# A change to a kernel

A Trainium2 kernel in raw Bass. Each change is traced through the code before it is run; then its result is given, and at the end why.

## The inputs

From the reference program:

~~~python
D_MODEL = 1024
BATCH = 1
SEQ = 256
DEPTH = 2
HEAD_DIM = 64
MLA_HEADS = 8
MLA_Q_RANK = 256
MLA_KV_RANK = 128
MLA_NOPE = 64
MLA_ROPE = 32
MLA_V = 64
DSA_HEADS = 4
IDX_HEADS = 8
IDX_DIM = 32
DSA_TOPK_MAX = 256
DIL_CONFIGS = ((128, 1), (512, 4), (2048, 16))
DIL_HEADS = 4
MIX_WIDTH = (MLA_HEADS + DSA_HEADS + DIL_HEADS) * HEAD_DIM
ROPE_THETA = 500000.0
ROT_HEAD_DIMS = HEAD_DIM // 4
ROT_IDX_DIMS = IDX_DIM // 4
Q_BLOCK = 128
N_GROUPS = 4
EXPERTS_PER_GROUP = 8
TOP_K_IN_GROUP = 2
EXPERT_HIDDEN = 256
DEEPNORM_ALPHA = (2.0 * DEPTH) ** 0.25
DEEPNORM_BETA = (8.0 * DEPTH) ** -0.25
LN_EPS = 1e-5
RMS_EPS = 1e-6
NEG_INF = -1e30
IN_SPLITS = (MLA_Q_RANK, MLA_KV_RANK, MLA_ROPE,
             DSA_HEADS * HEAD_DIM, HEAD_DIM, HEAD_DIM,
             IDX_HEADS * IDX_DIM, IDX_DIM, IDX_HEADS,
             3 * len(DIL_CONFIGS) * DIL_HEADS * HEAD_DIM)
IN_COLS = sum(IN_SPLITS)
GRID_W = 64
CTX_LEN = 256
N_MIXERS = 3
D_FF = 4 * D_MODEL
GLA_HEADS = 4
def setup_inputs(seed=0):
    out = dict(first_inputs(seed))
    for name, value in second_inputs(seed + 1).items():
        if name != "x":
            out[name + "_2"] = value
    return out
def setup_inputs(seed=0):
    import zlib
    import numpy as np
    out = dict(_drawn_inputs(seed))
    spreads = {}
    factors = {'mla_q_norm': 8.0,
     'mla_kv_norm': 8.0,
     'router_group_b': 8.0,
     'router_expert_b': 7.84,
     'gla_b_a2_2': 5.053,
     'gla_norm_2': 23.309,
     'ssd_conv_b_2': 8.0,
     'ssd_d_2': 8.0,
     'ssd_norm_2': 27.277}
    for name, (base, spread) in spreads.items():
        noise = np.random.default_rng([zlib.crc32(name.encode()), seed]).standard_normal(out[name].shape)
        drawn = base * np.exp(spread * noise) if base else spread * noise
        out[name] = __import__('jax').numpy.asarray(drawn.astype(out[name].dtype))
    for name, factor in factors.items():
        out[name] = (out[name] * factor).astype(out[name].dtype)
    return out
~~~

## The kernel

This version passes the check below. Parts that the changes do not touch are left out, as marked.

~~~python
import math
from contextlib import ExitStack
import numpy as np
import concourse.bass as bass
from concourse import mybir
F32 = mybir.dt.float32
F32R = mybir.dt.float32r
I32 = mybir.dt.int32
ALU = mybir.AluOpType
ACT = mybir.ActivationFunctionType
AX = mybir.AxisListType.X
P = 128
D = 1024
KT = D // P
SEQ = 256
# ... lines 16 to 27 left out
CHUNK = 512
# ... lines 29 to 32 left out
QUADS, MQ, PAIR = 12, 8, 256
PAIRS = QUADS // 2
STEPS_E = [(0, None), (1, 8), (2, None), (3, 9), (4, None), (5, 10), (6, 11), (7, None)]
TURN_OF = {q: n for n, q in enumerate(q for step in STEPS_E for q in step if q is not None)}
GATHER_IN = {0: 4, 1: 1, 3: 2, 4: 5, 5: 3}
GATHERS = [0] + list(GATHER_IN.values())
MC_IOTA, MC_LT, MC_ONE, MC_E32, MC_OVR, MC_THR, MC_J, MC_PAIR, MC_PQ = 0, 256, 384, 512, 544, 576, 584, 600, 606
# ... lines 40 to 81 left out
class Ring:
# ... lines 83 to 89 left out
    def bank(self, key):
        return self.at[key][0]
    def claim(self, eng, key, l=0, step=0):
        b, i = self.at[key]
        eng.wait_ge(self.empty[b], l * self.uses[b] + (i + 1) + step)
    def filled(self, eng, key, l=0, step=0):
        b, i = self.at[key]
        eng.wait_ge(self.full[b], l * self.uses[b] + (i + 2) + step)
    def read(self, eng, key, l=0, step=0):
# ... lines 99 to 102 left out
    def read_done(self, ins, key):
        ins.then_inc(self.empty[self.at[key][0]], 1)
def plan_block1(full, empty):
# ... lines 106 to 129 left out
    for n, k in enumerate(keys):
# ... lines 131 to 137 left out
    for a, o in STEPS_E:
        r.plan(("gu", a), 4)
        if o is not None:
# ... lines 141 to 145 left out
        if o is not None:
            r.plan(("hT", o), 7)
        for n in range(2):
            r.plan(("d", a, n), (6 if o is None else 4) + n)
        if o is not None:
# ... lines 151 to 156 left out
def block1(nc, io, c, XA, W, WLO, next_landed, dram_ada):
    X = XA[:, 0:TT, :]
    with ExitStack() as ctx:
        place = [ctx]
        def sb(name, shape, dt=F32):
            return place[0].enter_context(nc.sbuf_tensor(name, shape, dt))
        def sem(name):
            return ctx.enter_context(nc.semaphore(name))
        ident, tab = c["ident"], c["tab"]
        bank = c["banks"]
# ... lines 167 to 175 left out
        M8 = sb("M8", [P, 8])
        DW = sb("DW", [P, 3, TT, 3, 4])
        RT = sb("RT", [P, 6, TT, NROUT])
        BN = sb("BN", [P, TT, 2, 6])
        MV = sb("MV", [P, TT, 2])
# ... lines 181 to 186 stand in the diff
        with ExitStack() as low:
            XTH = low.enter_context(nc.sbuf_tensor("XTH", [P, KT, SEQ], F32R))
            XTL = low.enter_context(nc.sbuf_tensor("XTL", [P, KT, SEQ], F32R))
        QT = sb("QT", [P, 2, 4, SEQ])
# ... lines 191 to 193 left out
        with ExitStack() as low:
            WDH0 = low.enter_context(nc.sbuf_tensor("WDH0", [P, KT, CHUNK], F32R))
# ... lines 196 to 205 left out
        with ExitStack() as low:
            WDH = [WDH0, low.enter_context(nc.sbuf_tensor("WDH1", [P, KT, CHUNK], F32R))]
        CQT = sb("CQT", [P, 3, SEQ])
        O = sb("O", [P, TT, D])
# ... lines 210 to 216 left out
        WC = sb("WC", [P, 4, 2, D])
# ... lines 218 to 226 left out
        SELG = sb("SELG", [P, TT, PAIR], F32R)
        DG = sb("DG", [P, 2, 2, TT, P])
        ranked = DG[:].rearrange("p a s t n -> p (a s t n)")[:, 0:5 * NEXP].rearrange("p (b e) -> p b e", e=NEXP)
        MS, MS2 = ranked[:, 0:2], ranked[:, 2:5]
# ... lines 231 to 238 stand in the diff
        empty = [sem(f"a_empty{b}") for b in range(8)]
        r = plan_block1(full, empty)
        w_in = [sem(f"a_dense_landed{s}") for s in range(2)]
# ... lines 242 to 264 left out
        hot_rdy = sem("a_hot_experts")
        slot_rdy, wsel_rdy = sem("a_slots"), sem("a_pair_weights")
        diag_rdy = sem("a_diagonals")
        ids_rdy = sem("a_overflow_ids")
# ... lines 269 to 274 stand in the diff
        arow = sem("a_ada_rows")
        ctx_in = sem("a_context_rows")
        vec_in, cond_rdy = sem("a_condition_vectors"), sem("a_condition_ready")
        arow_st, acol_in = sem("a_ada_rows_stored"), sem("a_ada_columns")
# ... lines 279 to 288 left out
        block = ctx.enter_context(nc.Block())
# ... lines 290 to 295 left out
        def chunk_src(l, n, half):
            if n < N_IN:
                c0, c1 = n * CHUNK, min(IN_COLS, (n + 1) * CHUNK)
# ... lines 299 to 307 left out
            n0 = (n - MIX0) * CHUNK
            src = io["w_o"].rearrange("l (k p) n -> l p k n", p=P)[bass.ds(l, 1), :, 4 * half:4 * half + 4, n0:n0 + CHUNK]
            return one(src), WD[:, n % 2, 4 * half:4 * half + 4, :]
        def width(n):
            return min(CHUNK, IN_COLS - n * CHUNK)
# ... lines 313 to 315 left out
        def _(sp):
            for s in full + empty + used + [combined]:
                sp.sem_inc(s, 1)
            sp.sem_inc(start, 1)
            with sp.Fori(0, DEPTH, 1) as l:
                for n in range(MIX0):
                    if n >= 2:
                        r.filled(sp, last_use[n - 2], l)
                    else:
                        sp.wait_ge(used[0], l * QUADS + 1)
# ... lines 326 to 330 left out
                for u in range(12):
                    for half in range(2):
                        r.filled(sp, free[2 * u + half] if u < 3 else ("ada", u - 3), l)
                        sp.dma_start(ada_half(u, half), one(ada_src[bass.ds(l, 1), :, 4 * half:4 * half + 4, u * CHUNK:(u + 1) * CHUNK])
# ... lines 335 to 341 left out
                def load(q, k):
                    sp.wait_ge(used[k], l * QUADS + (TURN_OF[q] + 1))
                    if q == 0:
                        sp.nop(nofuse=True)
# ... lines 346 to 352 left out
                sp.nop(nofuse=True)
                load(0, 0)
                for q in range(1, MQ):
                    for k in range(3):
                        load(q, k)
            sp.wait_ge(used[0], DEPTH * QUADS + 1)
            for n, key in enumerate(list(after)[0:SLOTS]):
                for half in range(2):
                    sp.dma_start(W[:, n, 4 * half:4 * half + 4, 0:after[key].width],
                                 after[key].src[:, 4 * half:4 * half + 4, :]).then_inc(next_landed[n], 16)
        @block.gpsimd
        def _(pool):
# ... lines 365 to 371 stand in the diff
            pool.dma_start(XA[:, 2:4, :], io["ctx_2"][0].rearrange("(t p) n -> p t n", p=P)).then_inc(ctx_in, 16)
            with pool.Fori(0, DEPTH, 1) as l:
                lay = bass.ds(l, 1)
# ... lines 375 to 380 stand in the diff
                                   io["ada_b_2"].rearrange("l (n j x) -> l j n x", j=4, x=P)[lay, j].partition_broadcast(2).rearrange("p o n x -> p (o n) x")
                                   ).then_inc(abias_in, 16)
                pool.dma_start(GN[:, 0:QR].unsqueeze(1), io["mla_q_norm"][lay, :].partition_broadcast(P)).then_inc(consts_in, 16)
                pool.dma_start(GN[:, QR:QR + KVR].unsqueeze(1), io["mla_kv_norm"][lay, :].partition_broadcast(P)).then_inc(consts_in, 16)
# ... lines 385 to 392 left out
                for n, name in enumerate(("ln1_g", "ln1_b")):
                    pool.dma_start(LN[:, n, :].unsqueeze(1), io[name][lay, :].partition_broadcast(P)).then_inc(ln_in, 16)
                pool.wait_ge(arow, l + 1)
                pool.nop(nofuse=True)
# ... lines 397 to 400 left out
                pool.nop(nofuse=True)
# ... lines 402 to 408 left out
                for t in range(TT):
                    pool.wait_ge(xh_done, TT * l + t + 1)
                    pool.nop(nofuse=True)
                    last = nc.gpsimd.tensor_tensor(XL[:, t], X[:, t, :].rearrange("p (n k) -> p k n", k=KT), XH[:, t].bitcast(F32),
                                                   ALU.subtract)
                last.then_inc(xl_done, 1)
                pool.wait_ge(x_ready, 2 * TT * l + 2 * TT)
                pool.nop(nofuse=True)
                for n, name in enumerate(("ln2_g", "ln2_b")):
# ... lines 418 to 420 left out
        def _(pe):
            pe.wait_ge(start, 1)
            def turn(l, key, blocks, step=P):
                r.claim(pe, key, l)
                pe.nop(nofuse=True)
                for j, src in enumerate(blocks):
# ... lines 427 to 513 left out
            def project(l, n, t):
# ... lines 515 to 520 left out
                for k in range(KT):
                    if t == 0 and k % 2 == 0:
                        pe.wait_ge(u_lo, l * PER + 4 * (n - 1) + k // 2 + 1)
                        pe.nop(nofuse=True)
                    hi, lo = WDH[n % 2][:, k, 0:w], WDL[:, n % 2, k, 0:w]
                    for z, (x, a) in enumerate(((XTH, hi), (XTL, hi), (XTH, lo))):
# ... lines 527 to 532 left out
            def ranks(l):
# ... lines 534 to 536 left out
                pe.nop(nofuse=True)
                keep_busy(key, 4)
                pe.wait_ge(hot_rdy, l + 1)
                pe.nop(nofuse=True)
                before, ones = RC[:, MC_LT:MC_LT + P], RC[:, MC_ONE:MC_ONE + P]
# ... lines 542 to 544 left out
            def gather(l, j):
                if j == 0:
                    r.claim(pe, ("ga", 0, 0), l)
                    pe.nop(nofuse=True)
                    keep_busy(("ga", 0, 0), 4)
                pe.wait_ge(selg_rdy, l * PAIRS + (GATHERS.index(j) + 1))
                for half in range(4):
                    key = ("ga", j, half)
                    r.claim(pe, key, l)
                    for k in (2 * half, 2 * half + 1):
                        for t in range(TT):
                            for part, x in enumerate((XH, XL)):
# ... lines 557 to 560 left out
            def weights_landed(l, k, i):
                per = 64 if k == 2 else 128
                done = [q for q in TURN_OF if TURN_OF[q] <= TURN_OF[i]]
                pe.wait_ge(landed[k], l * (32 * MQ + per * (QUADS - MQ)) + sum(32 if q < MQ else per for q in done))
            def gate_up(l, a, o, between):
                quads = (a,) if o is None else (a, o)
# ... lines 567 to 569 left out
                for q in quads:
                    key = ("gu", q)
                    xg = XG[0 if q < MQ else 1]
                    for part in range(2):
# ... lines 574 to 581 left out
                        if part == 0:
                            last.then_inc(used[0], 1)
                            if between is not None and q == a:
# ... lines 585 to 588 left out
            def rows(l):
                for n in range(2):
# ... lines 591 to 593 left out
                    for s in range(2):
                        for t in range(TT):
                            c0 = (2 * s + t) * P
                            last = nc.tensor.matmul(bank[r.bank(key)][:, c0:c0 + P], RC[:, MC_ONE:MC_ONE + P],
                                                    DG[:, n, s, t, :], start=True, stop=True)
                    r.fill_done(last, key)
            def turn_hidden(l, i):
                r.read(pe, ("gu", i), l)
                turn(l, ("hT", i), [H[i // MQ][:, f, :] for f in range(2)])
            def down(l, i):
                r.read(pe, ("hT", i), l)
                weights_landed(l, 2, i)
                for n in range(2):
                    key = ("d", i, n)
                    r.claim(pe, key, l)
                    for f in range(2):
                        for g in range(4):
                            last = nc.tensor.matmul(bank[r.bank(key)][32 * g:32 * g + 32, :],
                                                    H[i // MQ][:, f, 32 * g:32 * g + 32],
                                                    WC[:, g, f, n * CHUNK:(n + 1) * CHUNK], start=(f == 0), stop=(f == 1))
                    r.fill_done(last, key)
                pe.drain().then_inc(used[2], 1)
            def combine(l, i):
                pe.wait_ge(swt_rdy, l * QUADS + (TURN_OF[i] + 1))
                for n in range(2):
                    r.read(pe, ("d", i, n), l)
                for t in range(TT):
                    for n in range(2):
# ... lines 622 to 629 stand in the diff
                    last.then_inc(combined, 1)
                else:
                    pe.drain().then_inc(combined, 1)
            with pe.Fori(0, DEPTH, 1) as l:
                for n in range(N_IN):
                    w = min(CHUNK, IN_COLS - n * CHUNK)
# ... lines 636 to 702 left out
                for n in range(2):
                    m = MIX0 + n
                    pe.wait_ge(w_in[m % 2], l * 16 * NCH + 32 * (m // 2) + 32)
                    for t in range(TT):
                        dense(l, ("mix", n, t), [XT[:, k, t * P:(t + 1) * P] for k in range(KT)],
                              [WD[:, m % 2, k, :] for k in range(KT)], CHUNK)
# ... lines 709 to 722 left out
                for a, o in STEPS_E:
# ... lines 724 to 727 left out
                    if o is not None:
# ... lines 729 to 739 left out
        def _(act):
            act.wait_ge(start, 1)
            def copy(l, key, dst, src, func=ACT.Copy):
                r.filled(act, key, l)
                r.read_done(nc.scalar.activation(dst, src, func), key)
# ... lines 745 to 775 left out
            with act.Fori(0, DEPTH, 1) as l:
# ... lines 777 to 780 left out
                for h in range(2):
                    nc.scalar.activation(XTH[:, 4 * h:4 * h + 4, :], XT[:, 4 * h:4 * h + 4, :], ACT.Copy).then_inc(xt_hi, 1)
                def high_weights(n):
                    act.wait_ge(w_in[n % 2], l * 16 * NCH + 32 * (n // 2) + 32)
                    act.nop(nofuse=True)
                    for q in range(4):
                        nc.scalar.activation(WDH[n % 2][:, 2 * q:2 * q + 2, 0:width(n)], WD[:, n % 2, 2 * q:2 * q + 2, 0:width(n)],
                                             ACT.Copy).then_inc(u_hi, 1)
# ... lines 789 to 802 left out
                for t in range(TT):
                    key = ("cT", t)
                    copy(l, key, CQT[:, :, t * P:(t + 1) * P], bank[r.bank(key)][:, 0:384].rearrange("p (k n) -> p k n", k=3))
                for n in range(2):
                    for t in range(TT):
                        key = ("q", n, t)
                        copy(l, key, QM[:, t, n * 384:(n + 1) * 384], bank[r.bank(key)][:, 0:384])
                for n in range(2):
                    for t in range(TT):
# ... lines 812 to 814 left out
                        nc.scalar.activation(KM[:, t, 4 * n:4 * n + 4, 0:NOPE], b[:, :, 0:NOPE], ACT.Copy)
                        r.read_done(nc.scalar.activation(
                            VM[:, t, 256 * n:256 * n + 256].rearrange("p (h d) -> p h d", h=4), b[:, :, NOPE:], ACT.Copy), key)
                for t in range(TT):
                    for h in range(2):
                        key = ("qiT", t, h)
                        copy(l, key, QIT[0:IDX_D, 4 * h:4 * h + 4, t * P:(t + 1) * P],
                             bank[r.bank(key)][0:IDX_D, :].rearrange("p (h n) -> p h n", h=4))
                copy(l, ("kiT",), KIT[:], bank[r.bank(("kiT",))][0:IDX_D, 0:SEQ])
                for t in range(TT):
                    n = (t + 1) * P
                    per = 4 if t == 0 else 2
                    for j in range(IDX_H // per):
                        key = ("rel", t, j)
                        copy(l, key, (REL0, REL)[t][:, j * per:(j + 1) * per, 0:n],
                             bank[r.bank(key)][:, 0:per * n].rearrange("p (h n) -> p h n", h=per), ACT.Relu)
                group_copies(l, 0)
                def weights_of(u):
                    n = (u % 2 + 1) * P
                    act.wait_ge(smax, l * 12 + (u + 1))
                    for h in range(4):
                        last = nc.scalar.activation(PR[:, u % 3, h, 0:n], PR[:, u % 3, h, 0:n], ACT.Exp,
                                                    bias=MX[:, u, h:h + 1], scale=1.0, accum_out=SM[:, u, h:h + 1])
                    last.then_inc(pexp, 1)
                weights_of(0)
                for u in range(12):
# ... lines 841 to 847 left out
                    if t == 0:
                        key = ("pT", u, 0)
                        copy(l, key, PT[:, 0, :, 0:P], bank[r.bank(key)][:, :].rearrange("p (h n) -> p h n", h=4))
                    else:
                        for j in range(2):
                            key = ("pT", u, j)
                            copy(l, key, PT[:, 1, 2 * j:2 * j + 2, :], bank[r.bank(key)][:, :].rearrange("p (h n) -> p h n", h=2))
# ... lines 855 to 860 left out
                def high_rows(l, t):
                    act.wait_ge(x_ready, 2 * TT * l + TT + t + 1)
                    nc.scalar.activation(XH[:, t], X[:, t, :].rearrange("p (n k) -> p k n", k=KT), ACT.Copy).then_inc(xh_done, 1)
# ... lines 864 to 875 left out
                for n, rdy in enumerate((slot_rdy, wsel_rdy)):
                    act.wait_ge(rdy, l + 1)
                    for s in range(2):
                        for t in range(TT):
                            by = SLOT[:, s, t:t + 1] if n == 0 else ST[:, 36 + 2 * s + t:37 + 2 * s + t]
                            last = nc.scalar.activation(DG[:, n, s, t, :], ident[:], ACT.Copy, scale=by)
                    last.then_inc(diag_rdy, 1)
                def overflow_load(q, k, ids, on):
                    act.wait_ge(used[k], l * QUADS + (TURN_OF[q] + 1))
                    act.nop(nofuse=True)
# ... lines 886 to 889 left out
                def silu(q):
                    key = ("gu", q)
                    r.filled(act, key, l)
                    nc.scalar.activation(SG[q // MQ][:], bank[r.bank(key)][:, 0:EH], ACT.Silu).then_inc(silu_rdy, 1)
                def turned(q):
# ... lines 895 to 901 stand in the diff
                            act.wait_ge(ids_rdy, l + 1)
                            act.nop(nofuse=True)
                        tiles = [4 * (o - MQ) + g for g in range(4)]
                        ids = [nc.scalar.value_load(OVI[0:1, j:j + 1], min_val=0, max_val=NEXP - 1) for j in tiles]
# ... lines 906 to 909 left out
                    if o is not None:
                        silu(o)
                    if a == 0:
                        for n in range(2):
                            key = ("row", n)
                            copy(l, key, ROW[:, 2 * n:2 * n + 2, :], bank[r.bank(key)][:, :].rearrange("p (s n) -> p s n", s=2))
                    turned(a)
                    if o is not None:
                        turned(o)
                    if o is not None:
                        overflow_load(o, 2, ids, on)
                    outputs(a)
                    if o is not None:
                        act.wait_ge(combined, l * QUADS + (TURN_OF[o] + 1))
# ... lines 924 to 930 left out
        def _(v):
            v.wait_ge(start, 1)
            TMP = [PR[:, 0, :, :].rearrange("p h n -> p (h n)"), PR[:, 1, :, :].rearrange("p h n -> p (h n)")]
            def rope(src, heads, half, f0):
# ... lines 935 to 940 left out
                v.nop(nofuse=True)
# ... lines 942 to 947 left out
                nc.vector.tensor_tensor(x1, tmp[0], tmp[1], ALU.subtract)
                return nc.vector.tensor_tensor(x2, tmp[2], tmp[3], ALU.add)
            def add_out(l, key, t, n):
                xs = X[:, t, n * CHUNK:(n + 1) * CHUNK]
                r.filled(v, key, l)
                r.read_done(nc.vector.scalar_tensor_tensor(xs, xs, ALPHA, bank[r.bank(key)][:, :], ALU.mult, ALU.add), key)
                v.drain()
                nc.vector.bn_stats(BN[:, t, n, :], xs)
            def layer_norm(l, nth, t):
# ... lines 957 to 961 left out
                v.nop(nofuse=True)
                nc.vector.scalar_tensor_tensor(X[:, t, :], X[:, t, :], MV[:, t, 0:1], LN[:, 0, :], ALU.subtract, ALU.mult)
                v.wait_ge(sq_out, 5 * l + 2 * nth + t + 1)
                v.nop(nofuse=True)
# ... lines 966 to 969 left out
            def soften(l, u):
# ... lines 971 to 977 left out
                for j in range(t + 1):
                    key = ("s", u, j)
                    r.filled(v, key, l)
                    r.read_done(nc.vector.scalar_tensor_tensor(
# ... lines 982 to 985 left out
                nc.vector.tensor_reduce(MX[:, u, :], PR[:, u % 3, :, 0:n], AX, ALU.max)
                v.drain()
                nc.vector.tensor_scalar(MX[:, u, :], MX[:, u, :], -1.0, None, ALU.mult).then_inc(smax, 1)
            def take_out(l, u):
# ... lines 990 to 993 left out
                if 2 <= g < 5:
                    return r.read_done(nc.vector.tensor_copy(OG[:, t, g - 2, :], src), key)
# ... lines 996 to 999 left out
                r.read_done(nc.vector.tensor_tensor(
                    O[:, t, c0:c0 + 256].rearrange("p (h d) -> p h d", h=4), src.rearrange("p (h d) -> p h d", h=4),
                    bc(ST[:, 24:28], 2, HD), ALU.mult), key)
            def gathered(l, j, half):
                key = ("ga", j, half)
                r.filled(v, key, l)
                r.read_done(nc.vector.tensor_copy(XG[j // 4][:, 2 * half:2 * half + 2, :],
                                                  bank[r.bank(key)][:, :].rearrange("p (k n) -> p k n", k=2)), key)
            def gather_selector(l, j):
                iota = RC[:, MC_IOTA:MC_IOTA + PAIR]
                for t in range(TT):
                    nc.vector.tensor_scalar(SELT[:, t, :], iota, SLOTP[:, j, t:t + 1], None, ALU.is_equal)
                v.drain()
                for t in range(TT):
                    last = nc.vector.scalar_tensor_tensor(SELG[:, t, :], iota, SLOTP[:, j, TT + t:TT + t + 1], SELT[:, t, :],
# ... lines 1015 to 1025 stand in the diff
                rank = bank[r.bank(key)][:, 0:TT * NEXP].rearrange("p (t e) -> p t e", t=TT)
                count = bank[r.bank(key)][:, TT * NEXP:(TT + 1) * NEXP]
                nc.vector.tensor_tensor(NGT, bc(count, 2, 7), bc(RC[:, MC_THR:MC_THR + 7], 1, NEXP), ALU.is_gt)
                nc.vector.tensor_tensor(RS[:, 0], rank, bc(RC[:, MC_E32:MC_E32 + NEXP], 1, TT), ALU.add)
                v.drain()
                nc.vector.tensor_reduce(OV[:, 0, :], NGT, AX, ALU.add)
                v.drain()
                nc.vector.tensor_tensor_scan(OV[:, 1, :], RC[:, MC_ONE:MC_ONE + NEXP], OV[:, 0, :], 0.0, ALU.mult, ALU.add)
                v.drain()
                nc.vector.tensor_tensor(OV[:, 2, :], OV[:, 1, :], OV[:, 0, :], ALU.subtract)
                v.drain()
                nc.vector.scalar_tensor_tensor(OV[:, 3, :], OV[:, 2, :], 32.0, RC[:, MC_OVR:MC_OVR + NEXP], ALU.mult, ALU.add)
                v.drain()
                r.read_done(nc.vector.scalar_tensor_tensor(RS[:, 1], rank, 32.0, bc(OV[:, 3, :], 1, TT), ALU.is_ge, ALU.mult), key)
# ... lines 1040 to 1044 left out
                nc.vector.tensor_reduce(SLOT[:], RSEL[:], AX, ALU.add).then_inc(slot_rdy, 1)
                v.drain()
                nc.vector.tensor_tensor(SLOTP[:], bc(SLOT[:].rearrange("p s t -> p (s t)"), 1, PAIRS),
                                        bc(RC[:, MC_PAIR:MC_PAIR + PAIRS], 2, 2 * TT), ALU.subtract)
                v.drain()
            def overflow_ids(l):
                j16 = RC[0:1, MC_J:MC_J + 16]
# ... lines 1052 to 1055 left out
                nc.vector.tensor_reduce(IDF[:, 0:16], IDC, AX, ALU.add)
                v.drain()
                nc.vector.tensor_scalar(IDF[:, 0:16], IDF[:, 0:16], NEXP - 1.0, None, ALU.min)
                v.drain()
# ... lines 1060 to 1066 stand in the diff
                def low_weights(n):
                    for q in range(4):
                        v.wait_ge(u_hi, l * PER + 4 * (n - 1) + q + 1)
                        v.nop(nofuse=True)
                        nc.vector.tensor_tensor(WDL[:, n % 2, 2 * q:2 * q + 2, 0:width(n)], WD[:, n % 2, 2 * q:2 * q + 2, 0:width(n)],
                                                WDH[n % 2][:, 2 * q:2 * q + 2, 0:width(n)].bitcast(F32), ALU.subtract).then_inc(u_lo, 1)
                for h in range(2):
                    v.wait_ge(xt_hi, 2 * l + h + 1)
                    v.nop(nofuse=True)
                    nc.vector.tensor_tensor(XTL[:, 4 * h:4 * h + 4, :], XT[:, 4 * h:4 * h + 4, :], XTH[:, 4 * h:4 * h + 4, :].bitcast(F32),
                                            ALU.subtract)
# ... lines 1078 to 1081 left out
                for t in range(TT):
                    for j, (c0, c1) in enumerate(((C_CQ, C_CKV), (C_CKV, C_KPE))):
# ... lines 1084 to 1092 left out
                for t in range(TT):
                    for j, (c0, c1) in enumerate(((C_CQ, C_CKV), (C_CKV, C_KPE))):
# ... lines 1095 to 1130 left out
                def index_best(t, rounds):
                    sc, mask, n = index_span(t)
                    for _ in range(rounds):
                        nc.vector.max(M8[:], sc)
                        v.drain()
                        nc.vector.match_replace(sc, M8[:], sc, TAKEN)
                        v.drain()
                def index_mask(t):
                    sc, mask, n = index_span(t)
                    nc.vector.tensor_scalar(sc, sc, 0.5 * TAKEN, NEG, ALU.is_gt, ALU.mult)
# ... lines 1141 to 1148 left out
                for u in range(12):
# ... lines 1150 to 1153 left out
                    r.read_done(nc.vector.tensor_tensor(AROW[:, u, :], bank[r.bank(key)][:, 0:P], ABIAS[:, u, :], ALU.add), key)
# ... lines 1155 to 1167 left out
                    if u == 9:
# ... lines 1169 to 1172 left out
                        nc.vector.tensor_tensor(DW[:, 0], bc(DW[:, 2, :, 0, :], 2, 3),
                                                MX[:, 4:10, :].rearrange("p (g t) h -> p t g h", g=3), ALU.subtract).then_inc(dilm, 1)
                    if u == 10:
# ... lines 1176 to 1178 left out
                        nc.vector.tensor_reduce(DW[:, 2, :, 0, :], DW[:, 0].rearrange("p t g h -> p t h g"), AX, ALU.add)
# ... lines 1180 to 1199 left out
                for t in range(TT):
                    key = ("rout", t)
                    r.filled(v, key, l)
                    r.read_done(nc.vector.tensor_tensor(RT[:, 0, t, :], bank[r.bank(key)][:, 0:NROUT], RB[:], ALU.add), key)
# ... lines 1204 to 1214 left out
                nc.vector.tensor_reduce(gmax, lg, AX, ALU.max)
                nc.vector.tensor_reduce(best1, le4, AX, ALU.max)
# ... lines 1217 to 1223 left out
                nc.vector.tensor_reduce(gone, ghot, AX, ALU.max)
                nc.vector.tensor_reduce(one_of, hot1, AX, ALU.max)
# ... lines 1226 to 1230 left out
                nc.vector.tensor_tensor(RT[:, 1, :, 0:GROUPS], lg, bc(gmax, 2, GROUPS), ALU.subtract).then_inc(rexp_in, 1)
                v.drain()
                nc.vector.tensor_reduce(best2, rest, AX, ALU.max)
                v.wait_ge(arow_st, l * 64 + 64)
                v.nop(nofuse=True)
# ... lines 1236 to 1239 left out
                nc.vector.tensor_tensor(best1, best2, best1, ALU.subtract)
# ... lines 1241 to 1244 left out
                nc.vector.tensor_reduce(one_of, hot2, AX, ALU.max)
                nc.vector.tensor_reduce(ST[:, 18:20], best1, AX, ALU.add).then_inc(rexp_in, 1)
# ... lines 1247 to 1256 left out
                nc.vector.tensor_reduce(ST[:, 32:34], RT[:, 1, :, 0:GROUPS], AX, ALU.add)
# ... lines 1258 to 1270 left out
                def hidden(q):
                    key = ("gu", q)
                    v.wait_ge(silu_rdy, l * QUADS + (TURN_OF[q] + 1))
# ... lines 1274 to 1284 stand in the diff
                    if o is not None:
                        hidden(o)
                    if a == 0:
# ... lines 1288 to 1296 stand in the diff
                            gathered(l, GATHER_IN[a], half)
                    if a + 1 in GATHER_IN:
                        gather_selector(l, GATHER_IN[a + 1])
                for t in range(TT):
# ... lines 1301 to 1303 left out
def setup(nc, io, c, X):
    ident, snake, ramp, tab = c["ident"], c["snake"], c["ramp"], c["tab"]
    with ExitStack() as ctx:
        def sb(name, shape, dt=F32):
            return ctx.enter_context(nc.sbuf_tensor(name, shape, dt))
# ... lines 1309 to 1314 left out
        angles_in = ctx.enter_context(nc.semaphore("setup_positions_loaded"))
        loaded = ctx.enter_context(nc.semaphore("setup_loaded"))
        reduced = ctx.enter_context(nc.semaphore("setup_reduced"))
        block = ctx.enter_context(nc.Block())
# ... lines 1319 to 1328 left out
        def _(v):
# ... lines 1330 to 1338 left out
            nc.vector.tensor_scalar(turns[:], turns[:], big, None, ALU.subtract)
# ... lines 1340 to 1358 left out
def constants(nc, ctx):
    def sb(name, shape):
        return ctx.enter_context(nc.sbuf_tensor(name, shape, F32))
    c = {"ident": sb("ident", [P, P]), "snake": sb("snake_perm", [P, P]), "ramp": sb("ramp", [P, 8]),
         "tab": sb("tab", [P, 2, TT, NFREQ]), "cond": sb("cond", [P, KT, 32]), "vecs": sb("vecs", [P, KT, 2]), "acols": sb("acols", [P, DEPTH, 4, KT, 2])}
    c["banks"] = [ctx.enter_context(nc.psum_tensor(f"bank{b}", [P, 512], F32)) for b in range(8)]
# ... lines 1365 to 1377 left out
ADA = 6 * D
class Stage:
    def __init__(self, src, width, last):
        self.src, self.width, self.last = src, width, last
# ... lines 1382 to 1524 left out
def block2(nc, io, c, XA, W, WLO, landed, dram_cum, dram_ada):
    with ExitStack() as ctx:
        def sb(name, shape, dt=F32):
            return ctx.enter_context(nc.sbuf_tensor(name, shape, dt))
        def sem(name):
            return ctx.enter_context(nc.semaphore(name))
        ident, snake, bank = c["ident"], c["snake"], c["banks"]
# ... lines 1532 to 1540 left out
        NGC = sb("NGC", [P, 2 * KT])
# ... lines 1542 to 1551 left out
        with ExitStack() as mlp:
            def ml(name, shape, dt=F32R):
                return mlp.enter_context(nc.sbuf_tensor(name, shape, dt))
# ... lines 1555 to 1748 left out
        def _(sp):
# ... lines 1750 to 1752 left out
            for n, key in enumerate(order):
# ... lines 1754 to 1769 left out
                if n >= SLOTS and old == ("gg", 1):
                    for a in range(2):
                        for s in range(2):
                            sp.dma_start(MB[:, a, s, :], dram_ada[0, s, (2 + 3 * a) * D:(3 + 3 * a) * D].partition_broadcast(P)).then_inc(mb_in, 16)
        @block.gpsimd
        def _(pool):
# ... lines 1776 to 1786 left out
            def gains_load():
                pool.wait_ge(x_rdy, X_LN[1])
                for a in range(2):
                    pool.dma_start(MB[:, a, 0, :], dram_ada[1, 0, (2 + 3 * a) * D:(3 + 3 * a) * D].partition_broadcast(P)).then_inc(mb2_in, 16)
            def low_piece(p):
                pool.wait_ge(g_hi, p + 1)
                nc.gpsimd.tensor_tensor(gp_low(p), gp_raw(p), gp_high(p).bitcast(F32), ALU.subtract).then_inc(g_lo, 1)
# ... lines 1794 to 1834 left out
        def _(pe):
# ... lines 1836 to 1972 left out
            def head_pre(h):
# ... lines 1974 to 1980 left out
                for z in range(2):
                    key = ("A", h, z)
                    r.claim(pe, key)
                    for ch in range(4):
                        sl = slice(ch * P, (ch + 1) * P)
# ... lines 1986 to 2204 left out
        def _(act):
            act.wait_ge(start, 1)
            def copy(key, dst, src, func=ACT.Copy, **kw):
                r.filled(act, key)
                r.read_done(nc.scalar.activation(dst, src, func, **kw), key)
# ... lines 2210 to 2221 left out
            def split(tag, s, lay, kind, high, js=range(4)):
                sl = slice(s * SEQ, (s + 1) * SEQ)
                for j in js:
# ... lines 2225 to 2231 left out
                    nc.scalar.activation(high[:, 2 * j:2 * j + 2, sl], UT[:, 2 * j:2 * j + 2, sl], ACT.Copy).then_inc(high_done, 1)
            def high_parts(i, q0, q1):
                for q, (kind, b, *rest) in tuple(enumerate(STEPS_F))[q0:q1]:
# ... lines 2235 to 2239 left out
                    nc.scalar.activation(piece_view(WPH, q), piece_src(i, q), ACT.Copy).then_inc(hi_done, 1)
# ... lines 2241 to 2244 left out
            def high_piece(p):
# ... lines 2246 to 2250 left out
                nc.scalar.activation(gp_high(p), gp_raw(p), ACT.Copy).then_inc(g_hi, 1)
# ... lines 2252 to 2306 left out
            def out_high(k):
                key = ("uT", "o0", k)
                r.filled(act, key)
                nc.scalar.activation(XHO[:, k, :], bank[r.bank(key)][:, :], ACT.Copy, scale=GGAIN[:, k % 2:k % 2 + 1]).then_inc(go_hi, 1)
# ... lines 2311 to 2355 left out
            nc.scalar.activation(PHI[:, 2, :, 0:2 * SH], W[:, n % SLOTS, :, 0:2 * SH], ACT.Copy).then_inc(dt_hi, 1)
            split("m1", 1, 1, 0, XHI)
            def conv_high(m):
# ... lines 2359 to 2363 left out
                nc.scalar.activation(PHI[:, m % 3], W[:, n % SLOTS, :, (m % 4) * P:(m % 4 + 1) * P], ACT.Copy).then_inc(conv_hi, 1)
# ... lines 2365 to 2446 left out
            def turned_out(g):
# ... lines 2448 to 2450 left out
                for q in range(2):
                    k = 2 * g + q
                    last = nc.scalar.activation(XTOK[:, 2 + q, g * SEQ:(g + 1) * SEQ], b[:, q * SEQ:(q + 1) * SEQ], ACT.Copy,
                                                scale=NGC[:, k:k + 1])
# ... lines 2455 to 2476 left out
        def _(v):
# ... lines 2478 to 2487 left out
            def normalize(nsq, t0, t1):
# ... lines 2489 to 2492 left out
                for t in range(t0, t1):
                    nc.vector.tensor_scalar(XA[:, t, :], XA[:, t, :], MV[:, t, 0:1], ST[:, 32 + t:33 + t],
                                            ALU.subtract, ALU.mult).then_inc(x_rdy, 1)
# ... lines 2496 to 2500 left out
            def lows(s, high, low, done, first):
                sl = slice(s * SEQ, (s + 1) * SEQ)
                for j in range(4):
                    v.wait_ge(high_done, first + 4 * s + j + 1)
                    nc.vector.tensor_tensor(low[:, 2 * j:2 * j + 2, sl], UT[:, 2 * j:2 * j + 2, sl], high[:, 2 * j:2 * j + 2, sl].bitcast(F32),
                                            ALU.subtract).then_inc(done, 1)
            def residual(name, args, nt, a, nsq, scale=None, between=None):
                v.wait_ge(*((mb_in, 64) if name == "gy" else (mb2_in, 32)))
                for n in range(2):
                    sl = slice(n * CHUNK, (n + 1) * CHUNK)
# ... lines 2511 to 2536 left out
            def low_part(i, q):
                v.wait_ge(hi_done, 64 * i + q + 1)
                nc.vector.tensor_tensor(piece_view(WPL, q), piece_src(i, q), piece_view(WPH, q).bitcast(F32),
                                        ALU.subtract).then_inc(lo_done, 1)
            def ffn(i, nt):
# ... lines 2542 to 2556 left out
                def sums(b, n):
                    if nt == 2 and b < NB - 1:
                        return
                    sl = slice(n * CHUNK, (n + 1) * CHUNK)
# ... lines 2561 to 2755 left out
            for lay, kind, n in ((0, 2, 0), (1, 0, 1), (1, 2, 2)):
                shift, scale = acols[:, lay, kind], acols[:, lay, kind + 1]
# ... lines 2758 to 2775 left out
            nc.vector.tensor_tensor(WLO[:, n, :, 0:2 * SH], W[:, n, :, 0:2 * SH], PHI[:, 2, :, 0:2 * SH].bitcast(F32),
                                    ALU.subtract).then_inc(dt_lo, 1)
# ... lines 2778 to 2781 left out
            def conv_low(m):
                w = (slice(None), number[("sc", m // 4)] % SLOTS, slice(None), slice((m % 4) * P, (m % 4 + 1) * P))
                v.wait_ge(conv_hi, m + 1)
                nc.vector.tensor_tensor(WLO[w], W[w], PHI[:, m % 3].bitcast(F32), ALU.subtract).then_inc(conv_lo, 1)
# ... lines 2786 to 2915 left out
            nc.vector.tensor_reduce(ST[:, 2:4], RMS[:], AX, ALU.add).then_inc(rms_rdy, 1)
# ... lines 2917 to 2937 left out
def hybrid_kernel(nc, io, out):
    with ExitStack() as ctx:
# ... lines 2940 to 2944 left out
        landed = [ctx.enter_context(nc.semaphore(f"b_weights_landed{s}")) for s in range(SLOTS)]
        X = XA[:, 0:TT, :]
# ... lines 2947 to 2953 left out
        stored = ctx.enter_context(nc.semaphore("stored"))
# ... lines 2955 to 2974 left out
~~~

## The check

Each version is built for the chip and then run in the instruction-level simulator with its race detector on. The run must end, and the outputs must be finite and agree with the reference within bounds. A version can fail by a data race, a semaphore race, a deadlock, NaN or inf, wrong values, a read of memory that it has not written, or a refusal by the build. The simulator fills memory that was never written with NaN and refuses most reads of bytes that still belong to an earlier tile.

## Change 1, to the kernel above

~~~diff
--- before.py
+++ after.py
@@ -181,6 +181,9 @@
         LN = sb("LN", [P, 2, D])
         RC = sb("RC", [P, MC_COLS])
         OVI = sb("OVI", [1, 32], I32)
+        with ExitStack() as low:
+            YLO = low.enter_context(nc.sbuf_tensor("YLO", [P, D], F32R))
+            SWT = low.enter_context(nc.sbuf_tensor("SWT", [P, 2, SEQ], F32))
         ABIAS = sb("ABIAS", [P, 12, P])
         place[0] = ExitStack()
         U = sb("U", [P, TT, IN_COLS])
@@ -231,8 +234,9 @@
         ROW = sb("ROW", [P, 4, SEQ])
         SG = [sb(f"SG{s}", [P, EH]) for s in range(2)]
         H = [sb(f"H{s}", [P, 2, P]) for s in range(2)]
-        Y = sb("Y", [P, D])
-        SWT = sb("SWT", [P, 2, SEQ])
+        Y = sb("Y", [P, D], F32R)
+        HOT = sb("HOT", [P, 2, SEQ], F32R)
+        WCOL = M8[:, 0:2]
         NGT = SWT[:].rearrange("p s n -> p (s n)")[:, 0:7 * NEXP].rearrange("p (e m) -> p e m", m=7)
         after = plan_chunks(io)
         full = [sem(f"a_full{b}") for b in range(8)]
@@ -269,6 +273,7 @@
         selg_rdy = sem("a_gather_selector")
         silu_rdy = sem("a_silu")
         swt_rdy = sem("a_scatter_selector")
+        y_high = sem("a_expert_rows_high_part")
         combined = sem("a_quad_combined")
         start = sem("a_counters_started")
         abias_zero, abias_in = sem("a_ada_bias_cleared"), sem("a_ada_bias")
@@ -365,7 +370,6 @@
             pool.wait_ge(start, 1)
             pool.dma_start(c["vecs"][:, :, 0], io["c_2"][0].rearrange("(k p) -> p k", p=P), allow_slow_non_contiguous=True).then_inc(vec_in, 16)
             pool.dma_start(c["vecs"][:, :, 1], io["c_ctx_2"].rearrange("(k p) -> p k", p=P), allow_slow_non_contiguous=True).then_inc(vec_in, 16)
-            pool.wait_ge(abias_zero, 1)
             pool.wait_ge(w_in[1], 32)
             pool.dma_start(MASK[:], io["masks"]).then_inc(mask_in, 16)
             pool.dma_start(RC[:], io["route"]).then_inc(mask_in, 16)
@@ -375,6 +379,9 @@
                 pool.wait_ge(w_in[1], l * 16 * NCH + 32)
                 pool.nop(nofuse=True)
                 pool.wait_ge(x_ready, 2 * TT * l + TT)
+                pool.nop(nofuse=True)
+                nc.gpsimd.memset(ABIAS[:], 0.0).then_inc(abias_zero, 1)
+                pool.wait_ge(abias_zero, l + 1)
                 pool.nop(nofuse=True)
                 for j in range(4):
                     pool.dma_start(ABIAS[32 * j:32 * j + 2],
@@ -622,8 +629,10 @@
                         key = ("y", t, n)
                         if i == 0:
                             r.claim(pe, key, l)
-                        last = nc.tensor.matmul(bank[r.bank(key)][:, :], SWT[:, 0, t * P:(t + 1) * P], Y[:, n * CHUNK:(n + 1) * CHUNK],
-                                                start=(i == 0), stop=(i == MQ - 1), skip_group_check=True)
+                        for z, y in enumerate((Y, YLO)):
+                            last = nc.tensor.matmul(bank[r.bank(key)][:, :], HOT[:, TURN_OF[i] % 2, t * P:(t + 1) * P],
+                                                    y[:, n * CHUNK:(n + 1) * CHUNK], start=(i == 0 and z == 0),
+                                                    stop=(i == MQ - 1 and z == 1), skip_group_check=True)
                         if i == MQ - 1:
                             r.fill_done(last, key)
                 if i != MQ - 1:
@@ -895,7 +904,12 @@
                     key = ("hT", q)
                     copy(l, key, H[q // MQ][:], bank[r.bank(key)][:, 0:2 * P].rearrange("p (f n) -> p f n", f=2))
                 def outputs(q):
-                    copy(l, ("d", q, 0), Y[:, 0:CHUNK], bank[r.bank(("d", q, 0))][:, :])
+                    b = TURN_OF[q] % 2
+                    act.wait_ge(swt_rdy, l * QUADS + (TURN_OF[q] + 1))
+                    for n in range(2):
+                        r.filled(act, ("d", q, n), l)
+                        nc.scalar.activation(Y[:, n * CHUNK:(n + 1) * CHUNK], bank[r.bank(("d", q, n))][:, :], ACT.Copy,
+                                             scale=WCOL[:, b:b + 1]).then_inc(y_high, 1)
                 for a, o in STEPS_E:
                     if o is not None:
                         if o == MQ:
@@ -1015,11 +1029,15 @@
                                                           ALU.is_equal, ALU.add)
                 last.then_inc(selg_rdy, 1)
             def scatter_selector(l, i):
-                pq = RC[:, MC_PQ + i:MC_PQ + i + 1]
+                pq, b = RC[:, MC_PQ + i:MC_PQ + i + 1], TURN_OF[i] % 2
                 for s in range(2):
                     nc.vector.scalar_tensor_tensor(SWT[:, s, :], ROW[:, s, :], pq, ROW[:, 2 + s, :], ALU.is_equal, ALU.mult)
                 v.drain()
-                nc.vector.tensor_tensor(SWT[:, 0, :], SWT[:, 0, :], SWT[:, 1, :], ALU.add).then_inc(swt_rdy, 1)
+                nc.vector.tensor_tensor(SWT[:, 0, :], SWT[:, 0, :], SWT[:, 1, :], ALU.add)
+                v.drain()
+                nc.vector.tensor_reduce(WCOL[:, b:b + 1], SWT[:, 0, :], AX, ALU.add)
+                nc.vector.tensor_scalar(HOT[:, b, :], SWT[:, 0, :], 0.0, None, ALU.is_gt)
+                v.drain().then_inc(swt_rdy, 1)
             def slots(l):
                 key = ("rank",)
                 r.filled(v, key, l)
@@ -1060,7 +1078,6 @@
                 nc.vector.tensor_copy(OVI[:], IDF[:]).then_inc(ids_rdy, 1)
             v.drain().then_inc(x_ready, TT)
             nc.vector.memset(ST[:, 9:10], 1.0).then_inc(sq_in, 1)
-            nc.vector.memset(ABIAS[:], 0.0).then_inc(abias_zero, 1)
             v.wait_ge(mask_in, 32)
             v.wait_ge(ctx_in, 16)
             with v.Fori(0, DEPTH, 1) as l:
@@ -1274,11 +1291,15 @@
                     r.read_done(nc.vector.tensor_tensor(H[q // MQ][:], SG[q // MQ][:].rearrange("p (n f) -> p f n", f=2),
                                                         bank[r.bank(key)][:, EH:2 * EH].rearrange("p (n f) -> p f n", f=2), ALU.mult), key)
                 def outputs(q):
-                    key = ("d", q, 1)
-                    r.filled(v, key, l)
-                    r.read_done(nc.vector.tensor_copy(Y[:, CHUNK:], bank[r.bank(key)][:, :]), key)
+                    b = TURN_OF[q] % 2
+                    for n in range(2):
+                        key, sl = ("d", q, n), slice(n * CHUNK, (n + 1) * CHUNK)
+                        v.wait_ge(y_high, l * 2 * QUADS + 2 * TURN_OF[q] + n + 1)
+                        v.nop(nofuse=True)
+                        r.read_done(nc.vector.scalar_tensor_tensor(YLO[:, sl], bank[r.bank(key)][:, :], WCOL[:, b:b + 1],
+                                                                   Y[:, sl].bitcast(F32), ALU.mult, ALU.subtract), key)
                 def scatter(q):
-                    v.wait_ge(combined, l * QUADS + (TURN_OF[q] + 1))
+                    v.wait_ge(combined, l * QUADS + max(TURN_OF[q], 1))
                     scatter_selector(l, q)
                 for a, o in STEPS_E:
                     hidden(a)
@@ -1288,9 +1309,10 @@
                         for n in range(2):
                             r.read(v, ("row", n), l)
                     scatter(a)
+                    if o is not None:
+                        scatter(o)
                     outputs(a)
                     if o is not None:
-                        scatter(o)
                         outputs(o)
                     if a in GATHER_IN:
                         for half in (1, 3):
~~~

### Trace

1. The hunks, in order.
   - Allocation: `YLO` [P, 1024] F32R and `SWT` [P, 2, 256] F32 are opened and closed just before `ABIAS`.
   - Allocation: `Y` becomes F32R, `HOT` [P, 2, 256] F32R takes the old `SWT` place, and `WCOL` is `M8[:, 0:2]`. `NGT` stays a view of `SWT`.
   - Semaphore `y_high` is new.
   - Pool: the wait on `abias_zero` before the masks goes. A memset of `ABIAS` per layer with a wait for `l + 1` comes in.
   - PE `combine`: two matmuls (`Y`, `YLO`) with `HOT[:, TURN_OF[i] % 2]`.
   - Act `outputs`: both halves of `Y`, scaled by `WCOL`, incrementing `y_high`.
   - Vector `scatter_selector`: also writes `WCOL` and `HOT`, with `swt_rdy` on a drain.
   - Vector prologue: the `ABIAS` memset goes.
   - Vector `outputs`: writes `YLO` and releases both d banks. `scatter` waits for `max(TURN_OF[q], 1)`.
   - Vector step loop: `scatter(o)` moves ahead of `outputs(a)`.

2. Space and aliasing. `YLO` is 4096 bytes per partition and `SWT` is 2048, together 6144. `ABIAS` is 12 * 128 * 4 = 6144, so it covers exactly both. `HOT` is 2048 bytes, what `SWT` took. Net growth is zero.

3. Does `ABIAS` collide with `YLO` or `SWT` inside a layer? Its printed reader is vector, `AROW[:, u, :] ... ABIAS[:, u, :]` for u in 0..11. The first `SWT` write is `NGT` in `slots`, on vector, after the router stage with many drains between. The wait on `abias_in` before the AROW read is in a left-out line. `YLO` is written later still. No collision there.

4. Does the next layer's memset hit live data? Pool waits for `x_ready` at 2 * TT * l + TT. With TT = 2 and l = 1 that is 6: the starting 2 plus all 4 of layer 0. The second norm's rows need the y banks filled, which `combine` does only at i = 7, the last entry of `STEPS_E`. By then the last `YLO` matmul into each bank is complete, since matmuls complete in program order by the Trainium skill's tensor-engine page. Vector's `SWT` reads are earlier. At l = 0 the starting increment of 2 suffices. The four DMAs follow `pool.wait_ge(abias_zero, l + 1)`, so the memset's own completion is awaited. Counts 1 and 2 have one printed incrementer.

5. Does the dropped pool wait protect something else? It ordered pool after vector's memset of `ABIAS`, and pool does not touch `ST`, which vector writes just before. The mask and route loads still wait for `start` and `w_in[1]`, and vector still waits for `mask_in` and `ctx_in`. Nothing is lost.

6. Operand legality. `HOT`, `Y` and `YLO` are all F32R, each written under that dtype by vector or act. The PSUM result stays in one 512-column bank. `scalar_tensor_tensor` in `outputs` has one PSUM tensor, one SBUF tensor and one [P, 1] scalar. The Trainium skill's PSUM page allows one PSUM tensor input, so this is legal. `ACT.Copy` with a per-partition scale has the same form as the `DG` writes.

7. Values. `SWT[p, token]` is the weight where the token's slot equals partition p's slot. Slots are built from per-expert ranks, so a row holds at most one nonzero. The row sum is then that weight, and `is_gt` 0.0 gives a one-hot row for a positive softmax-derived weight. An empty row gives `WCOL` 0 and `Y` 0. The product is `HOT` times (rounded `d*w` plus rounded remainder), equal to the old product within a small error.

8. Accumulation. For each (t, n), start is true only at i = 0, z = 0, and stop at i = 7, z = 1. Each key takes a whole bank, so the clearing at start touches no other open group by these keys. The quads between, 8 to 11 included, accumulate.

9. `HOT` and `WCOL` reuse. The turn order is 0, 1, 8, 2, 3, 9, 4, 5, 10, 6, 11, 7. `combined` starts at 1. `scatter` at turn n waits for l * 12 + n, hence turns up to n − 2 are combined. Turn 2 (quad 8) waits for 2: turn 0 is done, the last reader of buffer 0. Turn 11 waits for 11: turn 9 is done. At l = 1, turns 0 and 1 wait for 13: all 12 are done. Act and vector read `WCOL[b]` of turn n − 2 before that turn's combine. `M8` is rewritten by `nc.vector.max` next layer, after vector waited for every `y_high`. Reuse is covered.

10. `SWT` is single and now read only by vector: STT writes, drain, add, drain, reduce and compare, drain. Each read follows a drain, and the last drain carries `swt_rdy`, so PE and act see finished `HOT` and `WCOL`.

11. `y_high`. Act increments twice per turn; vector waits for l * 24 + 2 * turn + n + 1. First trip: 1 and 2. Quad 8 at turn 2: 5 and 6. Quad 7 at l = 0: 23 and 24. First at l = 1: 25. It starts at zero and is not among those started at 1. Act's second-step call sits in left-out lines after the printed `combined` wait.

12. d banks. Each key had one `read_done` and still has one, now both from vector. Act's read precedes `y_high`, which precedes vector's read and the release, so PE cannot refill early. Act reading half 1 while vector reads half 0 uses different banks, since the plan gives 4 + n or 6 + n.

13. May `Y` or `YLO` be overwritten while PE still reads? `combine(i)` waits `r.read(pe, ("d", i, n))` for both n, so both parts are complete before it reads. For o, act waits `combined` at turn(o) + 1, which covers a, and `y_high` carries that to vector. For a, vector's `scatter(a)` wait is now one turn weaker. Can `YLO` be hit when o is None, for example quad 2 after quad 8? `outputs(a)` waits for `y_high(a)`, from act's `Y` write. The old act code wrote `Y[:, 0:CHUNK]` at this place and already had to follow the previous combine. None of the waits that stood in front of that old write depended on this step's `scatter(a)`. The deciding placement of `combine` on PE is in left-out lines. The needed order was independent of the weakened wait, and `y_high` passes it on.

14. Deadlock. Act's `outputs(a)` now waits for `swt_rdy(a)`. Vector needs only `hidden(a)`, `hidden(o)`, the rows and earlier combines. Act issues `silu(o)`, the rows and `turned(o)` before `outputs(a)`. The moved `scatter(o)` waits for l * 12 + turn(a) + 1, the very value the old `scatter(a)` used at the same place. Act's wait for `combine(a)` needs vector's `outputs(a)`, which comes before `outputs(o)`. The d half-0 bank is released later, by vector after `y_high`. No cycle appears.

15. Weighing. No printed line gives a fault. The riskiest access is vector's write of `YLO` in a step without o, closed by `v.wait_ge(y_high, l * 2 * QUADS + 2 * TURN_OF[q] + n + 1)` following act's ordered `Y` write. Next is the `ABIAS` overlay, closed by the `x_ready` wait. The remaining doubt is an order race through left-out PE lines. The forecast is a pass.

Verdict before the run: it passes the check (chance of passing: 82 in 100).

### Result

The version passed the check. It also gave the right result on a Trainium2 chip.

## Why change 1 passed

A near version read memory that it had not written, or went out of bounds:

~~~text
RuntimeError: Attempt to read data for sbuf tensor ABIAS (id: 40) accessed memory that's potentially conflicting with
  - YLO (line 185, 
~~~

From that version to this one:

~~~diff
--- before.py
+++ after.py
@@ -371,5 +371,4 @@
             pool.dma_start(c["vecs"][:, :, 0], io["c_2"][0].rearrange("(k p) -> p k", p=P), allow_slow_non_contiguous=True).then_inc(vec_in, 16)
             pool.dma_start(c["vecs"][:, :, 1], io["c_ctx_2"].rearrange("(k p) -> p k", p=P), allow_slow_non_contiguous=True).then_inc(vec_in, 16)
-            pool.wait_ge(abias_zero, 1)
             pool.wait_ge(w_in[1], 32)
             pool.dma_start(MASK[:], io["masks"]).then_inc(mask_in, 16)
@@ -381,4 +380,7 @@
                 pool.nop(nofuse=True)
                 pool.wait_ge(x_ready, 2 * TT * l + TT)
+                pool.nop(nofuse=True)
+                nc.gpsimd.memset(ABIAS[:], 0.0).then_inc(abias_zero, 1)
+                pool.wait_ge(abias_zero, l + 1)
                 pool.nop(nofuse=True)
                 for j in range(4):
@@ -1029,5 +1031,4 @@
             def scatter_selector(l, i):
                 pq, b = RC[:, MC_PQ + i:MC_PQ + i + 1], TURN_OF[i] % 2
-                v.drain()
                 for s in range(2):
                     nc.vector.scalar_tensor_tensor(SWT[:, s, :], ROW[:, s, :], pq, ROW[:, 2 + s, :], ALU.is_equal, ALU.mult)
@@ -1078,5 +1079,4 @@
             v.drain().then_inc(x_ready, TT)
             nc.vector.memset(ST[:, 9:10], 1.0).then_inc(sq_in, 1)
-            nc.vector.memset(ABIAS[:], 0.0).then_inc(abias_zero, 1)
             v.wait_ge(mask_in, 32)
             v.wait_ge(ctx_in, 16)
~~~

The weak place is the overlay: `ABIAS` occupies 12 * 128 * 4 = 6144 bytes per partition, the same bytes as `YLO` (4096) and `SWT` (2048). Vector reads it over all partitions in `ABIAS[:, u, :]`. The four loads into `ABIAS[32 * j:32 * j + 2]` rewrite only 8 of the 128.

In the near version the only memset of `ABIAS` came from vector, before the layer loop. In the first layer `YLO` was then written over it. In the second layer the loads renewed 8 partitions, and the other 120 still held `YLO` and `SWT` data. The message names exactly that: a read of `ABIAS` on memory "potentially conflicting with" `YLO`. The reading instruction is not printed; it is likely the `AROW` add.

The passing version clears the tile inside the loop with `nc.gpsimd.memset(ABIAS[:], 0.0).then_inc(abias_zero, 1)`, and `pool.wait_ge(abias_zero, l + 1)` holds the loads until the clear is complete. The wait `x_ready` at 2 * TT * l + TT, which is 6 for l = 1, places the clear after the previous layer's expert work. The near version had that wait too, so ordering alone was not enough.

The deciding rule is the check's: most reads of bytes that still belong to an earlier tile are refused, this vector read among them. The chip run passed as well; no chip run of the near version is shown.

The trace in hindsight. The forecast was right. Step 4 decided it, by placing the new memset after the earlier reads and before the loads. It did not say why a clear is needed in each layer: the loads cover 8 of 128 partitions.

Step 15 is false in "the `ABIAS` overlay, closed by the `x_ready` wait". The near version had the same wait and failed; the memset in each layer, placed behind that wait, closes it.

Step 3 left the `abias_in` wait to a left-out line. Step 12 took the banks of the o quads from a plan whose lines are not printed. Step 13 rested on the left-out placement of `combine` and on the old code's order. The pass settles these doubts for the schedules that were run.

To carry over. When a buffer that was cleared once before a loop is overlaid with tiles written inside the loop, compare the partitions that each trip rewrites with those that it reads. Where a trip reads more than it rewrites, a clear in every trip cures it, ordered after the other tiles' last use and before the partial loads.
